# A change to a kernel

A Trainium2 kernel in raw Bass. Each change is traced through the code before it is run; then its result is given, and at the end why.

## The inputs

From the reference program:

~~~python
D_MODEL = 1024
BATCH = 1
SEQ = 256
DEPTH = 1
DEC_BATCH = 8
DEC_SEQ = 4
PAST_LEN = 2048
PAGE_SIZE = 128
ML_H = 4
ML_DK = 128
ML_DV = 128
ML_W = ML_H * ML_DV
MLSTM_CHUNK = 64
GD_H = 4
GD_DK = 128
GD_DV = 128
GD_W = GD_H * GD_DV
GD_CONV_CH = 2 * GD_H * GD_DK + GD_W
CONV_W = 4
GDN_CHUNK = 64
XA_H = 4
XA_DH = 128
XA_W = XA_H * XA_DH
MEM_LEN = 256
N_GROUPS = 4
EXPERTS_PER_GROUP = 4
N_EXPERTS = N_GROUPS * EXPERTS_PER_GROUP
TOP_K_IN_GROUP = 2
D_EXPERT = 512
EPS = 1e-6
IN_SIZES = (ML_H * ML_DK, ML_H * ML_DK, ML_W, ML_H, ML_H, ML_W,
            GD_CONV_CH, GD_H, GD_H, GD_W,
            XA_W,
            D_MODEL, D_MODEL, D_MODEL)
N_IN = sum(IN_SIZES)
kernel_name = 'hybrid_mlstm_gdn_memxattn_hmoe_step'
~~~

The reference program's inputs, by name, type and shape:

~~~text
x_prompt: float32 [1, 256, 1024]
x_sample: float32 [8, 4, 1024]
mem_prompt: float32 [1, 256, 1024]
cache_mem_k: float32 [1, 8, 256, 4, 128]
cache_mem_v: float32 [1, 8, 256, 4, 128]
state_mlstm_C: float32 [1, 8, 4, 128, 128]
state_mlstm_n: float32 [1, 8, 4, 128]
state_mlstm_m: float32 [1, 8, 4]
state_gdn_S: float32 [1, 8, 4, 128, 128]
state_gdn_conv: float32 [1, 8, 3, 1536]
norm_mix: float32 [1, 1024]
w_in: float32 [1, 1024, 7696]
b_igate: float32 [1, 4]
b_fgate: float32 [1, 4]
mlstm_norm: float32 [1, 512]
conv_w: float32 [1, 4, 1536]
a_log: float32 [1, 4]
dt_bias: float32 [1, 4]
gdn_norm: float32 [1, 128]
mem_norm: float32 [1, 1024]
w_mem_kv: float32 [1, 1024, 1024]
w_br_mlstm: float32 [1, 512, 1024]
w_br_gdn: float32 [1, 512, 1024]
w_br_xattn: float32 [1, 512, 1024]
w_out: float32 [1, 1024, 1024]
norm_ffn: float32 [1, 1024]
w_router_group: float32 [1, 1024, 4]
b_router_group: float32 [1, 4]
w_router_expert: float32 [1, 1024, 16]
b_router_expert: float32 [1, 16]
w_exp_gate: float32 [1, 16, 1024, 512]
w_exp_up: float32 [1, 16, 1024, 512]
w_exp_down: float32 [1, 16, 512, 1024]
final_norm: float32 [1024]
~~~

## The kernel

This version passes the check below. Parts that the changes do not touch are left out, as marked.

~~~python
from contextlib import ExitStack
import numpy as np
import concourse.bass as bass
from concourse import mybir
F32 = mybir.dt.float32
I32 = mybir.dt.int32
ALU = mybir.AluOpType
ACT = mybir.ActivationFunctionType
AX = mybir.AxisListType
D = 1024
KD = D // 128
SEQ, NB, DS = 256, 8, 4
NS = NB * DS
T = SEQ + NS
TILES = [(0, 128), (128, 128), (SEQ, NS)]
H, DH = 4, 128
W = H * DH
DA = DH + 1
# ... lines 19 to 21 left out
CCH = 3 * W
NCT = CCH // 128
HIST = CW - 1
MEM = 256
G, EG = 4, 4
E = G * EG
FE = 512
SLOTS = 64
EPS = 1e-6
NEG = -1e30
# ... lines 32 to 38 stand in the diff
O_Q, O_K, O_V = 0, W, 2 * W
O_IF = 3 * W
O_MO = O_IF + 2 * H
O_GQKV = O_MO + W
# ... lines 43 to 46 left out
C_ID, C_NEGP, C_NEGS, C_LVL = 0, 128, 256, 288
# ... lines 48 to 55 left out
C_ALL = C_RST + T
def constants():
# ... lines 58 to 72 left out
    n = np.arange(T)
    t[:, C_RST:C_RST + T] = np.where(n < SEQ, n % L != 0, n % DS != 0)
# ... lines 75 to 78 left out
def build(nc, a, out):
# ... lines 80 to 87 left out
    hT = sb("hT", 128, KD, T)
    brT = [sb(f"brT{j}", 128, H, T) for j in range(3)]
    small = sb("small", 128, SMALL)
    arena = sb("arena", 128, ARENA)
    flag = ctx.enter_context(nc.sbuf_tensor("flag", [1, 1], I32))
    PS = ctx.enter_context(nc.psum_tensor("PS", [128, 8, 512], F32))
    ident = cst[:, C_ID:C_ID + 128]
    at = [0]
    def tiny(*shape):
        n = int(np.prod(shape[1:]))
        v = small[0:shape[0], at[0]:at[0] + n]
        at[0] += n
        assert at[0] <= SMALL
        if len(shape) == 3:
            v = v.rearrange("p (a b) -> p a b", b=shape[2])
        if len(shape) == 4:
            v = v.rearrange("p (a b c) -> p a b c", b=shape[2], c=shape[3])
        return v
    def place(start, *shape):
        n = int(np.prod(shape[1:]))
        assert start + n <= ARENA, (start, shape)
        v = arena[0:shape[0], start:start + n]
        if len(shape) == 3:
            v = v.rearrange("p (a b) -> p a b", b=shape[2])
        if len(shape) == 4:
            v = v.rearrange("p (a b c) -> p a b c", b=shape[2], c=shape[3])
        return v, start + n
    NV = 2 * KD + H + 1 + NB * H
    vecT = tiny(128, NV)
    tailT = tiny(128, NCT, HIST * (NB + 1))
    V_MIX, V_MEM, V_ML, V_GD, V_N0 = 0, KD, 2 * KD, 2 * KD + H, 2 * KD + H + 1
    cwT = tiny(128, NCT, NB * HIST + CW)
    ss = tiny(128, 5)
# ... lines 121 to 127 stand in the diff
    cols = tiny(128, 3, 8, H)
    hs4 = tiny(128, 12, H)
    nst = tiny(128, NB * H + H)
    rst = tiny(128, 3)
    negmax = tiny(128, H)
    psumx = tiny(128, H)
    COL_RS, COL_W, COL_IW, COL_EN, COL_G, COL_B, COL_EG, COL_KD = range(8)
    full = [sem(f"full{b}") for b in range(8)]
# ... lines 136 to 139 left out
    def filled(name):
        b, n = uses[name]
        return full[b], n + 1
    def bank_of(name):
        return PS[:, uses[name][0], :]
    def freed(name):
        return free[uses[name][0]]
# ... lines 147 to 161 left out
    def taken(name):
        b, n = uses[name]
        return free[b], n + 1
# ... lines 165 to 178 left out
    xin, p = place(5828, 128, 5, D)
    memT, p = place(p, 128, KD, MEM)
    junk, p = place(p, 128, D)
    wg, p = place(p, 128, KD, 16)
# ... lines 183 to 199 left out
    num, p = place(p, 128, W)
    Cp, p = place(p, 128, H, DA)
    vblk1, _ = place(p, NS, NB, DA)
    vblk0, _ = place(M0, NS, NB, DA)
    vblk = [vblk0, vblk1]
    sform, p = place(p + NB * DA + NB * NS, 128, 5, H * NS)
    rowG, _ = place(M0 + 5120, H, T)
    nrow, _ = place(M0 + 5408, NB * H + H, 128)
    gtmp, _ = place(M0 + 4608, 128, W)
    rset, _ = place(p - 640, H, T)
    cvT, p = spare(0, 128, NCT, T)
    stmp, _ = spare(p, 128, 2, 4 * T)
# ... lines 212 to 217 left out
    Cs, _ = spare((RING - RING0) * UNIT - H * NB * DA, 128, H, NB, DA)
    qwm, _ = place(M0 + NB * DA, 128, H, NB, NS)
    tails, _ = place(M0, HIST * (NB + 1), CCH)
    mixed, p = place(B0, 128, 2, D)
# ... lines 222 to 224 left out
    mixT, p = place(p, 128, KD, T)
    xq, p = place(A0, 128, 3, W)
    xqT, p = place(p, 128, H, T)
    pr, p = place(p, 128, H, MEM)
    assert p <= B0
    spT, _ = place(A0, 128, 2, NB * 4 * NS)
    hcs, _ = place(A0 + 2 * NB * 4 * NS, 128, 128)
# ... lines 232 to 244 left out
    raw, p = place(A0, 128, 3, W)
    kb, p = place(p, 128, W)
# ... lines 247 to 255 left out
    vn, p = place(p, 128, W)
# ... lines 257 to 260 left out
    vnb[0], _ = place(q, NS, NB, DH)
# ... lines 262 to 266 left out
    x2, p = place(ARENA - 3 * D, 128, 3, D)
    h2p, p = place(0, 128, 3, D)
    h2T, p = place(p, 128, KD, T)
    Pm, p = place(p, 128, 3, E * SLOTS)
    Pw, p = place(p, 128, 3, E * SLOTS)
# ... lines 272 to 278 stand in the diff
    actb, p = place(p, 128, 2, 256)
    actT = [brT[0][:, :, :].rearrange("p a b -> p (a b)")[:, 256 * j:256 * j + 256] for j in range(2)]
    pws = [brT[1][:, :, :].rearrange("p a b -> p (a b)")[:, T * j:T * j + T] for j in range(2)]
    LG = tiny(128, 3, 20)
    oh = tiny(128, 3, 4)
    oh1 = tiny(128, 3, 4)
    oh2 = tiny(128, 3, 4)
    rtmp = tiny(128, 3, 4)
    rt1 = tiny(128, 12, 3)
    msk = tiny(128, 3, E)
    cmb = tiny(128, 3, E)
    rkm = tiny(128, 3, E)
    le4 = tiny(128, 3, E)
    wr = tiny(128, KD, 20)
    scrap = tiny(1, NSCRAP)
    oh3 = tiny(128, 3, 4)
    le12 = tiny(128, 12)
    R0, R1, R2 = (brT[j][0:H] for j in range(3))
    ROW_I, ROW_F, ROW_A, ROW_B = (R0[:, j, :] for j in range(4))
    ROW_Z, ROW_E = R1[:, 0:2, :], R1[:, 2:4, :]
    ROW_RS, ROW_W, ROW_IW, ROW_EN = (R1[:, j, :] for j in range(4))
    ROW_M, ROW_BC, ROW_G, ROW_KD = (R2[:, j, :] for j in range(4))
    ROW_RL, ROW_EG = ROW_BC, ROW_A
    def forms(t):
        if t < 2:
            return qTt, kTt, qwTt, dT, sT
        return [sform[:, j, :] for j in range(5)]
# ... lines 306 to 311 left out
    for name, o in (("q", O_Q), ("k", O_K), ("v", O_V), ("mo", O_MO), ("g0", O_GQKV), ("g1", O_GQKV + W),
                    ("g2", O_GQKV + 2 * W), ("xq", O_XQ), ("gout", O_GOUT)):
        units.append((name, cols_of(w_in, o)))
    for kind, j, n in (("br", 0, 0), ("gate", 0, 0), ("gate", 0, 1), ("gate", 2, 0), ("br", 2, 0), ("gate", 2, 1),
# ... lines 316 to 319 left out
        else:
            units.append((("gate", j, n), cols_of(w_in, O_GATE + j * D + n * 512)))
# ... lines 322 to 324 left out
    unit_no = {name: n for n, (name, _) in enumerate(units)}
# ... lines 326 to 356 left out
        before = slot_before[s_] // RING0 + 1
# ... lines 358 to 374 left out
        return PS[:, g_uses[(kind, j)][0], :]
    def gfull(kind, j):
        return full[g_uses[(kind, j)][0]]
    def gfree(kind, j):
# ... lines 379 to 386 stand in the diff
        def use(name, b):
            uses[name] = (b, count[b])
            if count[b]:
                pe.wait_ge(free[b], count[b])
            count[b] += 1
            return PS[:, b, :]
# ... lines 393 to 395 left out
        pe.transpose(o[:, 0:NV], vrow, ident[0:NV, 0:NV]).then_inc(full[6], 1)
        for j in (3, 4, 0, 1, 2):
            n = NS if j == 2 else 128
            pe.wait_ge(sg("x_norm"), (3, 4, 0, 1, 2).index(j) + 1)
            for hf in range(2):
                o = use(("xT", j, hf), (2 * j + hf) % 6)
                for c in range(4):
                    ins = pe.transpose(o[:, c * n:(c + 1) * n],
                                       xin[0:n, j, 512 * hf + 128 * c:512 * hf + 128 * c + 128],
                                       ident[0:n, 0:n])
                ins.then_inc(full[(2 * j + hf) % 6], 1)
        def samples(o, src, chunks, w, done):
            for k in range(chunks):
                for c in range(4):
                    ins = pe.matmul(o[NS * c:NS * c + NS, 0:128], src[:, k, SEQ:T], w(k)[:, 128 * c:128 * c + 128],
                                    start=(k == 0), stop=(k == chunks - 1))
            ins.then_inc(done, 1)
        def project(name, src, tiles, banks):
            pe.wait_ge(*unit_ready(name))
            for t, b in zip(tiles, banks):
                t0, n = TILES[t]
                o = use((name, t), b)
                if t == 2:
                    samples(o, src, KD, lambda k: unit(name)[:, 512 * k:512 * k + 512], full[b])
                    continue
                for k in range(KD):
                    ins = pe.matmul(o[0:n, :], src[:, k, t0:t0 + n], unit(name)[:, 512 * k:512 * k + 512],
                                    start=(k == 0), stop=(k == KD - 1))
                ins.then_inc(full[b], 1)
            unit_last[name] = (name, tiles[-1])
        pe.wait_ge(*taken(("xT", 4, 1)))
        project("kvK", memT, (0, 1), (0, 1))
        project("kvV", memT, (0, 1), (2, 3))
        pe.wait_ge(*taken(("kvK", 1)))
        for hf in range(2):
            o = use(("KT", hf), 4 + hf)
            for h in range(2):
                for m in range(2):
                    ins = pe.transpose(o[:, 256 * h + 128 * m:256 * h + 128 * m + 128],
                                       memk[:, m, 128 * (2 * hf + h):128 * (2 * hf + h) + 128], ident)
# ... lines 436 to 439 left out
        for c in range(NCT):
            ins = pe.transpose(o[:, c * nr:(c + 1) * nr], crow[:, 128 * c:128 * c + 128], ident[0:nr, 0:nr])
# ... lines 442 to 445 left out
        for j in range(4):
            for k in range(KD):
                ins = pe.matmul(o[32 * j:32 * j + 4, 0:T], wg[:, k, 4 * j:4 * j + 4], hT[:, k, :],
                                start=(k == 0), stop=(k == KD - 1))
        ins.then_inc(full[6], 1)
        for u, name in enumerate(("q", "k", "v", "mo")):
            b0 = 3 * (u % 2)
            project(name, hT, (0, 1, 2), (b0, b0 + 1, b0 + 2))
# ... lines 454 to 456 left out
        for t, (t0, n) in enumerate(TILES):
            for j, r in enumerate(rows8):
                c = (t * 8 + j) * H
                ins = pe.transpose(o[0:n, c:c + H], r[:, t0:t0 + n], ident[0:H, 0:H])
        ins.then_inc(full[7], 1)
        o = use("dec", 6)
        for j, r in enumerate((ROW_IW, ROW_EG)):
            for h in range(H):
# ... lines 465 to 468 left out
                ins = pe.matmul(o[:, c + 4:c + NCH], sel, r[:, SEQ + DS - 1:T:DS], start=False,
                                stop=(j == 1 and h == H - 1), skip_group_check=True)
        ins.then_inc(full[6], 1)
        def masked_rows(name, b, row, t):
            t0, n = TILES[t]
            neg = cst[0:n, C_NEGS:C_NEGS + n] if t == 2 else cst[0:n, C_NEGP:C_NEGP + n]
            o = use(name, b)
            pe.matmul(o[0:n, 0:H * n].rearrange("p (h l) -> p h l", h=H), ident[0:n, 0:n],
                      bc(neg.unsqueeze(1), n, H, n), start=True, stop=False)
            for h in range(H):
                ins = pe.matmul(o[0:n, h * n:(h + 1) * n], cst[0:H, C_SEL + 128 * h:C_SEL + 128 * h + n],
                                row[:, t0:t0 + n], start=False, stop=(h == H - 1))
            ins.then_inc(full[b], 1)
        def turn(name, b, src, n):
            o = use(name, b)
            for h in range(H):
                ins = pe.transpose(o[:, h * n:(h + 1) * n], src[:, 128 * h:128 * h + 128], ident[0:n, 0:n])
            ins.then_inc(full[b], 1)
        def fill(k):
# ... lines 488 to 492 left out
            for kk in range(KD):
                ins = pe.matmul(o[:, 0:T], unit(u)[:, 512 * kk + 128 * c:512 * kk + 128 * c + 128],
                                hT[:, kk, :], start=(kk == 0), stop=(kk == KD - 1))
            ins.then_inc(full[b], 1)
            unit_last[u] = ("cv", k)
# ... lines 498 to 512 stand in the diff
            for h in range(H):
                ins = pe.matmul(o[0:n, h * n:(h + 1) * n], kx[:, h * n:(h + 1) * n], qx[:, h * n:(h + 1) * n],
                                start=True, stop=True)
            ins.then_inc(full[0], 1)
# ... lines 517 to 519 left out
            oo = [use(("num", t, 0), 4), use(("num", t, 1), 5)] if t < 2 else None
            for h in range(H) if t < 2 else ():
                pe.matmul(oo[h // 2][0:n, (h % 2) * DA:(h % 2 + 1) * DA], sx[0:n, h * n:(h + 1) * n],
# ... lines 523 to 526 left out
            if t < 2:
                for c in range(2):
# ... lines 529 to 535 left out
                    for h in range(H):
                        ins = pe.matmul(oo[h // 2][r, (h % 2) * DA:(h % 2 + 1) * DA],
                                        qwx[:, h * n + L * c:h * n + L * c + L], Cp[:, h, :],
# ... lines 539 to 549 left out
            else:
                o = use(("num", t, 0), 4)
                pe.wait_ge(sg("qwm"), 1)
                for h in range(H):
                    pe.matmul(o[NS * h:NS * h + NS, 0:DA], sx[0:n, h * n:(h + 1) * n],
# ... lines 555 to 560 left out
                for h in range(H):
                    pe.wait_ge(sg("vblk"), h + 1)
                    for g, (b0, b1) in enumerate(((0, 3), (3, 6), (6, 8))):
                        bk = (1, 2, 3)[g]
                        o = use(("Cs", h, g), bk)
                        pe.matmul(o[:, 0:(b1 - b0) * DA], k_t[0:n, t, 128 * h:128 * h + 128],
                                  vblk[h % 2][:, b0:b1, :].rearrange("p b v -> p (b v)"),
                                  start=True, stop=True).then_inc(full[bk], 1)
# ... lines 569 to 576 stand in the diff
        def scores(so, b):
            pe.wait_ge(*taken(("KbT", b, 0)))
            pe.wait_ge(*taken(("KbT", b, 1)))
            for h in range(H):
# ... lines 581 to 585 left out
                ins.then_inc(sg("K_read"), 1)
        pe.wait_ge(sg("tailT"), 1)
        for g in range(3):
            o = use(("tail", g), g)
# ... lines 590 to 596 stand in the diff
        for t in range(2):
            t0 = 128 * t
            pe.wait_ge(*taken(("xqT", t)))
# ... lines 600 to 610 stand in the diff
                o = use(("prT", t, m), 4 + m)
                for h in range(H):
                    ins = pe.transpose(o[:, 128 * h:128 * h + 128], pr[:, h, 128 * m:128 * m + 128], ident)
                ins.then_inc(full[4 + m], 1)
# ... lines 615 to 624 left out
        for b in range(NB):
            pe.wait_ge(sg(f"Kb{b % 2}"), 16 * (b // 2 + 1))
            for g in range(2):
                o = use(("KbT", b, g), 2 + g + 2 * (b % 2))
                for h in (2 * g, 2 * g + 1):
                    for m in range(2):
                        ins = pe.transpose(o[:, MEM * (h % 2) + 128 * m:MEM * (h % 2) + 128 * m + 128],
                                           Kb[b % 2][:, m, 128 * h:128 * h + 128], ident)
                ins.then_inc(full[2 + g + 2 * (b % 2)], 1)
            if b == 0:
                project("gout", hT, (2,), (7,))
# ... lines 636 to 640 left out
        for m in range(2):
            ins = pe.transpose(o[:, 128 * m:128 * m + 128], pr[:, 0, 128 * m:128 * m + 128], ident)
# ... lines 643 to 658 left out
        pe.transpose(o[:, 0:128], hcs, ident).then_inc(full[7], 1)
        def merge_part(j, nn, t, x):
# ... lines 661 to 666 left out
            wb_ = lambda k: unit(("br", j))[:, D * k + 512 * nn:D * k + 512 * nn + 512]
            if t == 0 and x == 0:
                pe.wait_ge(*unit_ready(("gate", j, nn)))
            if x < 2:
                for k in range(4 * x, 4 * x + 4):
                    ins = pe.matmul(PS[:, bg, :], hT[:, k, t0:t0 + n], wg_(k), start=(k == 0), stop=(k == KD - 1))
# ... lines 673 to 681 left out
            if x == 3:
                samples(PS[:, bg, :], hT, KD, wg_, full[bg])
# ... lines 684 to 686 left out
        def part_at(t, point):
            for _ in range(PART_AT[t][point]):
                if parts_done[0] < len(PARTS):
                    merge_part(*PARTS[parts_done[0]])
                    parts_done[0] += 1
        parts_done, merges = [0], [0]
# ... lines 693 to 705 stand in the diff
            pe.wait_ge(sg("gq"), 4 * t + 2)
            turn(("kbT", t), 0, kb[0:n, :], n)
            pe.wait_ge(sg("gq"), 4 * t + 3)
            turn(("qT2", t), 1, raw[0:n, 0, :], n)
            pe.wait_ge(sg("gq"), 4 * t + 4)
            turn(("qdT", t), 2, qd[0:n, :], n)
            part_at(t, "forms")
            pe.wait_ge(*taken(("qT2", t)))
            pe.wait_ge(*taken(("qdT", t)))
            for name, b, x in ((("KK", t), 3, kbT), (("QK", t), 4, qT)):
# ... lines 716 to 720 left out
            part_at(t, "KK")
            nl = 2 if t == 2 else LEVELS
            for k in range(nl):
# ... lines 724 to 727 left out
                for h in range(H):
                    ins = pe.matmul(o[0:n, h * n:(h + 1) * n], Ak[k % 2][0:n, h * n:(h + 1) * n],
                                    ident[0:n, 0:n] if k == 0 else Tm[0:n, h * n:(h + 1) * n],
# ... lines 731 to 748 left out
                part_at(t, "level")
# ... lines 750 to 758 left out
            if t < 2:
                for c in range(2):
# ... lines 761 to 765 left out
                    o = use(("vn", t, c), 4)
                    for h in range(H):
                        hc = slice(h * n + L * c, h * n + L * c + L)
                        hv = slice(128 * h, 128 * h + 128)
                        pe.matmul(o[r, hv], Um[0:n, hc], raw[0:n, 2, hv], start=(h == 0), stop=False,
# ... lines 771 to 774 left out
                    part_at(t, "vn")
                    pe.wait_ge(*taken(("vn", t, c)))
                    o = use(("So", t, c), 0)
                    for h in range(H):
                        hv = slice(128 * h, 128 * h + 128)
                        ins = pe.matmul(o[:, hv], kd[r, hv], vn[r, hv], start=True, stop=True)
                    ins.then_inc(full[0], 1)
                    o = use(("go", t, c), 1)
                    for h in range(H):
# ... lines 784 to 787 left out
                        ins = pe.matmul(o[r, hv], QKT[r, hc], vn[r, hv], start=False, stop=(h == H - 1),
                                        skip_group_check=True)
                    ins.then_inc(full[1], 1)
            else:
# ... lines 792 to 798 left out
                for h in range(H):
                    pe.matmul(o[hp[h], 0:DH], Um[0:n, hc[h]], raw[0:n, 2, hv[h]], start=True, stop=False,
# ... lines 801 to 812 left out
                for h in range(H):
                    ins = pe.matmul(o[hp[h], 0:DH], QKT[0:n, hc[h]], vn[0:n, hv[h]], start=False, stop=True,
                                    skip_group_check=True)
                ins.then_inc(full[1], 1)
                for h in range(H):
                    pe.wait_ge(sg("vnb"), h + 1)
                    for g in range(2):
                        bk = (0, 3)[g]
                        o = use(("So2", h, g), bk)
                        pe.matmul(o, kd[0:n, hv[h]], vnb[h % 2][:, 4 * g:4 * g + 4, :].rearrange("p b v -> p (b v)"),
# ... lines 823 to 830 stand in the diff
        pe.wait_ge(*taken(("hbT", 2)))
        def turn_mixed(t, hf):
            pe.wait_ge(sg("mixed"), 3 * hf + t + 1)
            t0, n = TILES[t]
            o = use(("mixT", t, hf), hf)
            if t == 2:
                pe.transpose(o[:, 0:128], mixs[:, hf, :], ident).then_inc(full[hf], 1)
                return
            for c in range(4):
                ins = pe.transpose(o[:, c * n:(c + 1) * n],
                                   mixed[0:n, t, 512 * hf + 128 * c:512 * hf + 128 * c + 128],
                                   ident[0:n, 0:n])
# ... lines 843 to 851 left out
        for t in range(3):
            pe.wait_ge(*taken(("mixT", t, 0)))
            pe.wait_ge(*taken(("mixT", t, 1)))
            for nn in range(2):
                project(("out", nn), mixT, (t,), (2 + (2 * t + nn) % 4,))
        for t, (t0, n) in enumerate(TILES):
            pe.wait_ge(sg("h2p"), t + 1)
            for hf in range(2):
                o = use(("h2T", t, hf), 6 + hf)
                for c in range(4):
                    ins = pe.transpose(o[:, c * n:(c + 1) * n],
                                       h2p[0:n, t, 512 * hf + 128 * c:512 * hf + 128 * c + 128],
                                       ident[0:n, 0:n])
# ... lines 865 to 878 stand in the diff
        o = use("rank", 2)
        for t, (t0, n) in enumerate(TILES):
            for u in range(t + 1):
                ins = pe.matmul(o[0:n, E * t:E * t + E],
                                cst[0:n, C_TRI:C_TRI + n] if u == t else ones[:, 0:n],
                                msk[0:TILES[u][1], u, :], start=(u == 0), stop=(u == t))
        for u, (t0, n) in enumerate(TILES):
            ins = pe.matmul(o[0:1, 3 * E:4 * E], ones[0:n, 0:1], msk[0:n, u, :], start=(u == 0), stop=(u == 2))
        ins.then_inc(full[2], 1)
        def slots_T(p=None):
            for e in range(E // 2):
# ... lines 890 to 895 left out
                for t, (t0, n) in enumerate(TILES):
                    ins = pe.transpose(o[:, t0:t0 + n], Pw[0:n, t, 128 * e:128 * e + 128], ident[0:n, 0:n])
# ... lines 898 to 902 left out
        def group(p, g):
# ... lines 904 to 911 left out
            for pr_ in range(2):
                for e in (2 * pr_, 2 * pr_ + 1):
# ... lines 914 to 920 left out
                    for k in range(KD):
                        for hf in range(2):
                            ins = pe.matmul(o[64 * hf:64 * hf + 64, :], hg[:, k, 64 * e:64 * e + 64],
                                            ring[:, s0:s0 + 2, 512 * k + 256 * hf:512 * k + 256 * hf + 256],
                                            start=(k == 0), stop=(k == KD - 1))
# ... lines 926 to 928 left out
                for e in (2 * pr_, 2 * pr_ + 1):
# ... lines 930 to 932 left out
                    for c in range(2):
                        ins = pe.transpose(o[:, 128 * c:128 * c + 128], actb[:, e % 2, 128 * c:128 * c + 128], ident)
# ... lines 935 to 941 left out
                for nn in range(2):
                    o = gbank("dn", 2 * pr_ + nn)
                    for c in range(4):
                        hf, cc = c // 2, c % 2
                        for x in range(2):
                            w = ring[:, gslot(("d", 2 * pr_ + x)), D * c + 512 * nn:D * c + 512 * nn + 512]
# ... lines 948 to 962 left out
        with pe.Fori(0, G) as g:
            group(0, g)
        pe.wait_ge(sg("flag"), 1)
        most = pe.value_load(flag[0:1, 0:1], min_val=0, max_val=T)
        with pe.If(most > SLOTS):
            with pe.Fori(1, PASSES) as p:
                pe.wait_ge(sg("Pm"), p + 1)
                slots_T(p)
                with pe.Fori(0, G) as g:
                    group(p, g)
    @block.sync
    def _(sp):
# ... lines 975 to 977 left out
        for x, n in ((a["norm_mix"][0], KD), (a["mem_norm"][0], KD), (a["mlstm_norm"][0], H),
# ... lines 979 to 984 left out
        for j, (t0, n) in enumerate(TILES):
# ... lines 986 to 996 left out
        def load_group(p, g, first):
            for u, (kind, e) in enumerate(G_UNITS):
                if first and G_SLOTS[u % RING] >= RING0 and u < RING:
                    if u == 0:
                        sp.wait_ge(*filled(("hbT", 2)))
# ... lines 1002 to 1025 left out
        with sp.Fori(1, G) as g:
            load_group(0, g, False)
        sp.wait_ge(sg("flag"), 1)
        most = sp.value_load(flag[0:1, 0:1], min_val=0, max_val=T)
        with sp.If(most > SLOTS):
            with sp.Fori(1, PASSES) as p:
                load_group(p, 0, False)
                with sp.Fori(1, G) as g:
                    load_group(p, g, False)
        for t, (t0, n) in enumerate(TILES):
            y = out["y_prompt"][0, t0:t0 + n, :] if t < 2 else out["y_sample"].rearrange("b s d -> (b s) d")
            sp.wait_ge(sg("y"), t + 1)
            sp.dma_start(y, x2[0:n, t, :]).then_inc(sg("y_out"), 16)
        sp.wait_ge(sg("y_out"), 48)
    @block.gpsimd
    def _(pool):
# ... lines 1042 to 1051 stand in the diff
        pool.dma_start(crow[0:NB * HIST, :], a["state_gdn_conv"][0].rearrange("b s c -> (b s) c")) \
            .then_inc(sg("crow_in"), 16)
        pool.dma_start(crow[NB * HIST:, :], a["conv_w"][0]).then_inc(sg("crow_in"), 16)
        pool.dma_start(wr[:, :, 0:G], a["w_router_group"][0].rearrange("(p c) n -> p c n", c=KD)).then_inc(sg("wr_in"), 16)
        pool.dma_start(wr[:, :, G:20], a["w_router_expert"][0].rearrange("(p c) n -> p c n", c=KD)).then_inc(sg("wr_in"), 16)
# ... lines 1057 to 1066 left out
        pool.dma_start(out["m_s"][0].rearrange("b h -> h b"), ROW_M[:, SEQ + DS - 1:T:DS], allow_slow_non_contiguous=True).then_inc(sg("m_out"), 16)
# ... lines 1068 to 1084 left out
        pool.wait_ge(*filled(("haT", 2)))
# ... lines 1086 to 1098 left out
        for h in range(H):
            if h == 2:
                pool.wait_ge(*filled(("raw", 2, 2)))
# ... lines 1102 to 1111 left out
        pool.wait_ge(*filled(("hbT", 2)))
        for t, (t0, n) in enumerate(TILES):
# ... lines 1114 to 1116 left out
        pool.dma_start(gfin, a["final_norm"].partition_broadcast(128)).then_inc(sg("gfin_in"), 16)
# ... lines 1118 to 1120 left out
    def _(act):
# ... lines 1122 to 1124 left out
        for i, j in enumerate((3, 4, 0, 1, 2)):
# ... lines 1126 to 1128 left out
            astep(run(rstd[0:n, j:j + 1], ss[0:n, j:j + 1], ACT.Ln, scale=1.0 / D, bias=EPS))
# ... lines 1130 to 1148 left out
        act.wait_ge(sg("small_in"), 16 * 9)
        astep(run(bias4[:, 4:5], bias4[:, 3:4], ACT.Exp))
        act.wait_ge(*filled("gates"))
        run(ROW_B, bank_of("gates")[96:100, 0:T], ACT.Exp, scale=-1.0).then_inc(sg("rowB"), 1)
# ... lines 1153 to 1155 left out
        for t, (t0, n) in enumerate(TILES):
            rows_out("q", t, q_t, 1.0)
        for t, (t0, n) in enumerate(TILES):
# ... lines 1159 to 1166 left out
        for t, (t0, n) in enumerate(TILES):
# ... lines 1168 to 1177 left out
        for t, (t0, n) in enumerate(TILES):
            qx, kx, qwx, dx, sx = forms(t)
# ... lines 1180 to 1183 left out
            act.wait_ge(*filled(("dl", t)))
# ... lines 1185 to 1190 left out
            ins.then_inc(freed(("dl", t)), 1)
# ... lines 1192 to 1195 left out
            if t:
                act.wait_ge(*filled(("haT", t - 1)))
            if t == 2:
                act.wait_ge(*filled(("num", t, 0)))
                for h in range(H):
                    ins = run(num[0:n, DH * h:DH * h + DH], bank_of(("num", t, 0))[n * h:n * h + n, 0:DH], ACT.Copy)
            for g in range(2) if t < 2 else ():
                act.wait_ge(*filled(("num", t, g)))
                ins = run(num[0:n, 256 * g:256 * g + 256].rearrange("p (h v) -> p h v", h=2),
                          bank_of(("num", t, g))[0:n, 0:2 * DA].rearrange("p (h v) -> p h v", h=2)[:, :, 0:DH],
# ... lines 1206 to 1212 left out
        act.wait_ge(*filled(("haT", 2)))
# ... lines 1214 to 1222 left out
        for g in range(3):
            if g == 0:
                act.wait_ge(*filled(("haT", 2)))
            copy_out(("tail", g), tails[:, 512 * g:512 * g + 512], bank_of(("tail", g))[0:HIST * (NB + 1), :])
        act.wait_ge(sg("conv"), 3)
        for t, (t0, n) in enumerate(TILES):
            rows_out("xq", t, xq, QSCALE)
# ... lines 1230 to 1233 left out
        for t, (t0, n) in enumerate(TILES):
            copy_out(("xqT", t), xqT[:, :, t0:t0 + n],
                     bank_of(("xqT", t))[:, 0:H * n].rearrange("p (h l) -> p h l", h=H))
        for i in range(2):
# ... lines 1238 to 1241 left out
            for h in range(H):
                name = ("xs", i, h // 2)
# ... lines 1244 to 1275 left out
            parts_done[0] += 1
            if x >= 2:
                merge_out(j, nn, t)
        def part_at(t, point):
            for _ in range(PART_AT[t][point]):
# ... lines 1281 to 1289 stand in the diff
                copy_out(("raw", t, g), raw[0:n, g, :], bank_of(("raw", t, g))[0:n, :], wait=False)
            act.preload_act_table_set("natural_log_exp_and_others")
            act.wait_ge(sg("gss"), t + 1)
            astep(run(hs4[0:n, 0:2, :], hs4[0:n, 0:2, :], ACT.Ln, bias=EPS))
            run(hs4[0:n, 2:4, :], hs4[0:n, 0:2, :], ACT.Exp, scale=-0.5).then_inc(sg("gss_r"), 1)
            act.preload_act_table_set("exp_and_others")
            part_at(t, "raw")
# ... lines 1297 to 1305 left out
            part_at(t, "forms")
            part_at(t, "KK")
            for k in range(1, 2 if t == 2 else LEVELS):
                copy_out(("X", t, k), Xm[0:n, 0:H * n], bank_of(("X", t, k))[0:n, 0:H * n])
                part_at(t, "level")
            copy_out(("wT", t), kbT[:, 0:H * n], bank_of(("wT", t))[:, 0:H * n], scale=-1.0)
            if t < 2:
                for c in range(2):
                    r = slice(L * c, L * c + L)
                    copy_out(("vn", t, c), vn[r, :], bank_of(("vn", t, c))[r, :])
                    part_at(t, "vn")
                    act.wait_ge(*filled(("go", t, c)))
                    copy_out(("go", t, c), Xm[r, :], bank_of(("go", t, c))[r, :], wait=False)
            else:
                act.wait_ge(*filled("vn2"))
                for h in range(H):
                    ins = run(vn[0:n, DH * h:DH * h + DH], bank_of("vn2")[n * h:n * h + n, 0:DH], ACT.Copy)
# ... lines 1323 to 1327 left out
                for h in range(H):
                    part_at(t, "vn")
            part_at(t, "hb")
# ... lines 1331 to 1343 left out
        def rms_x2(t, n, where):
            astep(run(where[0:n, :], x2[0:n, t, :], ACT.Square, accum_out=rst[0:n, t:t + 1]))
            astep(run(rst[0:n, t:t + 1], rst[0:n, t:t + 1], ACT.Ln, scale=1.0 / D, bias=EPS))
            run(rst[0:n, t:t + 1], rst[0:n, t:t + 1], ACT.Exp, scale=-0.5).then_inc(sg("rst"), 1)
        act.preload_act_table_set("natural_log_exp_and_others")
        for t, (t0, n) in enumerate(TILES):
# ... lines 1350 to 1355 left out
        def slots_out(p=None):
            for e in range(E // 2):
                b, k = uses[("PwT", e)] if p is None else t_order(e, p)
                act.wait_ge(full[b], k + 1)
                run(PwT[:, e, :], PS[:, b, 0:T], ACT.Copy).then_inc(free[b], 1)
# ... lines 1361 to 1393 left out
        for t, (t0, n) in enumerate(TILES):
# ... lines 1395 to 1397 left out
    def _(dve):
        tt, ts, stt = dve.tensor_tensor, dve.tensor_scalar, dve.scalar_tensor_tensor
        cp = dve.tensor_copy
# ... lines 1401 to 1405 left out
        cp(vecT, bank_of("vec")[:, 0:NV]).then_inc(freed("vec"), 1)
        for i, j in enumerate((3, 4, 0, 1, 2)):
            n = NS if j == 2 else 128
            dve.wait_ge(sg("rstd"), i + 1)
            ts(xin[0:n, j, :], xin[0:n, j, :], rstd[0:n, j:j + 1], None, ALU.mult).then_inc(sg("x_norm"), 1)
# ... lines 1411 to 1423 left out
        dve.wait_ge(sg("small_in"), 16 * 9)
# ... lines 1425 to 1463 left out
        for t, (t0, n) in enumerate(TILES):
# ... lines 1465 to 1473 left out
        for t, (t0, n) in enumerate(TILES):
# ... lines 1475 to 1482 left out
        for t, (t0, n) in enumerate(TILES):
# ... lines 1484 to 1488 left out
        for t, (t0, n) in enumerate(TILES):
# ... lines 1490 to 1501 left out
        for t, (t0, n) in enumerate(TILES):
            qx, kx, qwx, dx, sx = forms(t)
# ... lines 1504 to 1508 left out
            if t == 1:
                dve.wait_ge(*filled(("num", 0, 1)))
            cp(qwx[:, 0:H * n], bank_of(("qwT", t))[:, 0:H * n]).then_inc(freed(("qwT", t)), 1)
            dve.wait_ge(*taken(("dl", t)))
# ... lines 1513 to 1525 left out
            if t < 2:
                update(t, 0)
                update(t, 1)
                if t == 1:
                    cp(nst[:, NB * H:], Cp[:, :, DH]).then_inc(sg("Cp"), 1)
            else:
                dve.wait_ge(sg("Cs_in"), 16 * H)
                dstep(cp(Cs[:, :, :, DH], vecT[:, V_N0:V_N0 + NB * H].rearrange("p (b h) -> p h b", h=H)))
                dve.wait_ge(*filled(("num", 1, 1)))
# ... lines 1535 to 1545 left out
                for h in range(H):
# ... lines 1547 to 1555 left out
                    cp(nst[:, h:NB * H:H], Cs[:, h, :, DH]).then_inc(sg("Cs"), 1)
            dve.wait_ge(sg("num_in"), t + 1)
            if t < 2:
                for g in range(2):
                    cp(hs4[0:n, 0, 2 * g:2 * g + 2],
                       bank_of(("num", t, g))[0:n, 0:2 * DA].rearrange("p (h v) -> p h v", h=2)[:, :, DH]) \
                        .then_inc(freed(("num", t, g)), 1)
                dve.wait_ge(*taken(("num", t, 1)))
            else:
                for h in range(H):
                    ins = cp(hs4[0:n, 0, h:h + 1], bank_of(("num", t, 0))[n * h:n * h + n, DH:DA])
                ins.then_inc(freed(("num", t, 0)), 1)
            dve.wait_ge(*taken(("num", t, 0)))
# ... lines 1569 to 1580 left out
            tt(num[0:n, :], num[0:n, :], mo[0:n, t, :], ALU.mult).then_inc(sg("ha"), 1)
            dve.wait_ge(*filled(("haT", t)))
            tt(brT[0][:, :, t0:t0 + n], bank_of(("haT", t))[:, 0:H * n].rearrange("p (h l) -> p h l", h=H),
               bc(vecT[:, V_ML:V_ML + H].unsqueeze(2), 128, H, n), ALU.mult).then_inc(freed(("haT", t)), 1)
        dve.wait_ge(*taken(("haT", 2)))
# ... lines 1586 to 1593 left out
        for g in range(3):
            for j in range(CW - 1):
                for c in range(4 * g, 4 * g + 4):
                    w = cwT[:, c, NB * HIST + j:NB * HIST + j + 1]
                    xp = cin[:, c, j:j + SEQ]
                    xs = cis[:, c, :].rearrange("p (b s) -> p b s", b=NB)[:, :, j:j + DS]
# ... lines 1600 to 1627 left out
        for i in range(2):
            for g in range(2):
                dve.wait_ge(*filled(("xs", i, g)))
# ... lines 1631 to 1636 left out
            dve.wait_ge(*taken(("xs", i, 1)))
# ... lines 1638 to 1642 left out
            cp(prT[:, 1, :], bank_of(("prT", i, 1))).then_inc(freed(("prT", i, 1)), 1)
# ... lines 1644 to 1658 left out
        ts(pr[:, 0, :], pr[:, 0, :], psumx[:, 0:1], None, ALU.mult).then_inc(sg("pr"), 1)
# ... lines 1660 to 1698 left out
        for t, (t0, n) in enumerate(TILES):
            dve.wait_ge(*taken(("raw", t, 2)))
# ... lines 1701 to 1725 left out
            cp(kbT[:, 0:H * n], bank_of(("kbT", t))[:, 0:H * n]).then_inc(freed(("kbT", t)), 1)
            dve.wait_ge(*filled(("qdT", t)))
            cp(qdT[:, 0:H * n], bank_of(("qdT", t))[:, 0:H * n]).then_inc(freed(("qdT", t)), 1)
            dve.wait_ge(*taken(("dG", t)))
            dve.wait_ge(*filled(("KK", t)))
            tt(AT[0:n, 0:H * n], bank_of(("KK", t))[0:n, 0:H * n], dG[0:n, 0:H * n], ALU.mult) \
                .then_inc(freed(("KK", t)), 1)
# ... lines 1733 to 1770 left out
            if t < 2:
                for c in range(2):
                    ch = 2 * t + c
                    part_at(t, "vn")
# ... lines 1775 to 1784 left out
            else:
# ... lines 1786 to 1792 left out
                def masked_values(h):
                    if h >= 2:
                        dve.wait_ge(*filled(("So2", h - 2, 1)))
                    tt(vnb[h % 2], bc(vn[0:n, 128 * h:128 * h + 128].unsqueeze(1), n, NB, DH),
# ... lines 1797 to 1799 left out
                for h in range(H):
# ... lines 1801 to 1811 left out
                    part_at(t, "vn")
            part_at(t, "hb")
# ... lines 1814 to 1817 left out
            dstep(tt(heads(kb[0:n, :]), heads(Xm[0:n, :]), wide(s4(7)), ALU.mult))
            tt(kb[0:n, :], kb[0:n, :], gout[0:n, t, :], ALU.mult).then_inc(sg("hb"), 1)
            dve.wait_ge(*filled(("hbT", t)))
            ts(brT[1][:, :, t0:t0 + n], bank_of(("hbT", t))[:, 0:H * n].rearrange("p (h l) -> p h l", h=H),
               vecT[:, V_GD:V_GD + 1], 0.5, ALU.mult, ALU.mult).then_inc(freed(("hbT", t)), 1)
        while parts_done[0] < len(PARTS):
            part()
        def mixed_out(t, hf):
            t0, n = TILES[t]
            dve.wait_ge(*filled(("mixT", t, hf)))
            ts(mixT[:, 4 * hf:4 * hf + 4, t0:t0 + n],
# ... lines 1829 to 1837 left out
        def scale_x2(t):
            n = TILES[t][1]
            dve.wait_ge(sg("rst"), t + 1)
            ts(h2p[0:n, t, :].rearrange("p (c f) -> p f c", c=KD), x2[0:n, t, :].rearrange("p (f c) -> p f c", c=KD),
               rst[0:n, t:t + 1], None, ALU.mult).then_inc(sg("h2p"), 1)
        for t, (t0, n) in enumerate(TILES):
# ... lines 1844 to 1858 left out
        for t, (t0, n) in enumerate(TILES):
            for hf in range(2):
                dve.wait_ge(*filled(("h2T", t, hf)))
                tt(h2T[:, 4 * hf:4 * hf + 4, t0:t0 + n],
# ... lines 1863 to 1874 stand in the diff
        flat = lambda x: x.rearrange("p t e -> p (t e)")
        w4 = lambda x: bc(x.unsqueeze(2), 128, 3, 4)
        def best(o, x, m):
            dstep(dve.tensor_reduce(m, x, AX.X, ALU.max))
# ... lines 1879 to 1881 left out
        best(oh, LG[:, :, 0:G], rt1[:, 0, :])
        tt(rtmp, LG[:, :, 0:G], w4(rt1[:, 0, :]), ALU.subtract).then_inc(sg("lge"), 1)
        le = LG[:, :, G:20]
        lesel = rkm[:, :, 0:4]
        for g in range(G):
# ... lines 1887 to 1897 left out
        dstep(ts(rt1[:, 6, :], rt1[:, 5, :], 1.0, None, ALU.add))
# ... lines 1899 to 1905 left out
        for g in range(G):
# ... lines 1907 to 1912 left out
        for t, (t0, n) in enumerate(TILES):
            dstep(stt(rkm[0:n, t, :], bank_of("rank")[0:n, E * t:E * t + E], 1.0, msk[0:n, t, :], ALU.add, ALU.mult))
        dstep(dve.tensor_reduce(rt1[0:1, 11, 0:1], bank_of("rank")[0:1, 3 * E:4 * E], AX.X, ALU.max))
        cp(flag[0:1, 0:1], rt1[0:1, 11, 0:1]).then_inc(sg("flag"), 1)
        mark(freed("rank"), 1)
        def choices(p):
# ... lines 1919 to 1924 left out
            then(ts(le4, rkm, -1.0, None, ALU.add))
# ... lines 1926 to 1937 left out
        def group(p, g):
# ... lines 1939 to 1943 left out
            for pr_ in range(2):
# ... lines 1945 to 1959 left out
                cp(outp[:, 512:1024], gbank("dn", 2 * pr_ + 1)).then_inc(gfree("dn", 2 * pr_ + 1), 1)
# ... lines 1961 to 1977 left out
        with dve.If(most > SLOTS):
            with dve.Fori(1, PASSES) as p:
                for e in (2, 3):
                    dve.wait_ge(*moved("dn", e, p - 1, G - 1))
                dve.wait_ge(*moved("y", 11, p - 1, G - 1))
                ts(rkm, rkm, -float(SLOTS), None, ALU.add).then_inc(sg("shift"), 1)
# ... lines 1984 to 1989 left out
        for t, (t0, n) in enumerate(TILES):
# ... lines 1991 to 2016 left out
~~~

## The check

Each version is built for the chip and then run in the instruction-level simulator with its race detector on. The run must end, and the outputs must be finite and agree with the reference within bounds. A version can fail by a data race, a semaphore race, a deadlock, NaN or inf, wrong values, a read of memory that it has not written, or a refusal by the build. The simulator fills memory that was never written with NaN and refuses most reads of bytes that still belong to an earlier tile.

## Change 1, to the kernel above

~~~diff
--- before.py
+++ after.py
@@ -32,7 +32,7 @@
 RING, UNIT = 6, 4096
 RING0 = 4
 NSCRAP = 40
-ARENA, SMALL = 19056, 1600
+ARENA, SMALL = 19056, 1620
 QSCALE = DH ** -0.5
 PASSES = -(-T // SLOTS)
 LEVELS = 6
@@ -121,7 +121,7 @@
     rstd = tiny(128, 5)
     gffn = tiny(128, KD)
     bias4 = tiny(H, 5)
-    brt = tiny(20, 1)
+    brb = tiny(128, 20)
     m0 = tiny(H, NB)
     dec = tiny(128, H, NCH)
     gl = tiny(128, H, NCH)
@@ -272,7 +272,6 @@
     PwT, p = place(p, 128, E // 2, T)
     hg, p = place(p, 128, KD, 4 * SLOTS)
     assert p <= ARENA - 3 * D
-    lgT, _ = place(3 * D + KD * T, 20, T)
     gfin = hT[:, :, :].rearrange("p a b -> p (a b)")[:, 0:D]
     outp, p = place(3 * D, 128, D)
     ea, p = place(p, 128, 2, 256)
@@ -379,8 +378,8 @@
         return free[g_uses[(kind, j)][0]]
     FILL = [[[0], [1], [2], [3], [4]], [[5], [6], [7], [], [8]], [[9], [], [10], [11], [], []]]
     PARTS = [(j, nn, t, x) for j in (0, 2) for nn in range(2) for t in range(3) for x in ((0, 1, 2) if t < 2 else (3,))]
-    PART_AT = [{"raw": 3, "forms": 1, "KK": 1, "level": 1, "vn": 1, "hb": 1}] * 2 + \
-        [{"raw": 1, "forms": 1, "KK": 1, "level": 1, "vn": 1, "hb": 1}]
+    PART_AT = [{"raw": 2, "forms": 2, "KK": 1, "level": 1, "vn": 1, "hb": 1}] * 2 + \
+        [{"raw": 2, "forms": 0, "KK": 1, "level": 1, "vn": 0, "hb": 1}]
     block = ctx.enter_context(nc.Block())
     @block.tensor
     def _(pe):
@@ -498,15 +497,18 @@
         def fill_at(t, point):
             for k in FILL[t][point]:
                 fill(k)
-        for t, (t0, n) in enumerate(TILES):
-            qx, kx, qwx, dx, sx = forms(t)
+        def first_forms(t):
+            n = TILES[t][1]
             pe.wait_ge(*taken(("q", t)))
             turn(("qT", t), 0, q_t[0:n, t, :], n)
             pe.wait_ge(*taken(("k", t)))
             turn(("kT", t), 1, k_t[0:n, t, :], n)
+            masked_rows(("dl", t), 3, ROW_RL, t)
+        first_forms(0)
+        for t, (t0, n) in enumerate(TILES):
+            qx, kx, qwx, dx, sx = forms(t)
             pe.wait_ge(sg("qw"), t + 1)
             turn(("qwT", t), 2, q_t[0:n, t, :], n)
-            masked_rows(("dl", t), 3, ROW_RL, t)
             fill_at(t, 0)
             pe.wait_ge(*taken(("kT", t)))
             o = use(("sc", t), 0)
@@ -569,8 +571,11 @@
                     fill_at(t, 2 + h)
             if t < 2:
                 fill_at(t, 4)
+                first_forms(t + 1)
+            else:
+                project("xq", hT, (0,), (2,))
             pe.wait_ge(sg("ha"), t + 1)
-            turn(("haT", t), 0, num[0:n, :], n)
+            turn(("haT", t), 5, num[0:n, :], n)
         pe.wait_ge(sg("nst"), 1)
         o = use("nT", 3)
         pe.transpose(o[0:NB * H + H, 0:128], nst, ident).then_inc(full[3], 1)
@@ -590,7 +595,7 @@
             for c in range(4):
                 ins = pe.transpose(o[0:HIST * (NB + 1), 128 * c:128 * c + 128], tailT[:, 4 * g + c, :], ident)
             ins.then_inc(full[g], 1)
-        project("xq", hT, (0, 1, 2), (2, 3, 4))
+        project("xq", hT, (1, 2), (3, 4))
         for t, (t0, n) in enumerate(TILES):
             pe.wait_ge(*taken(("xq", t)))
             turn(("xqT", t), t % 2, xq[0:n, t, :], n)
@@ -600,11 +605,13 @@
             if t == 0:
                 pe.wait_ge(*taken(("KT", 1)))
             for g in range(2):
-                o = use(("xs", t, g), 2 + g)
+                bk = 2 + g - 2 * t
+                o = use(("xs", t, g), bk)
                 for h in (2 * g, 2 * g + 1):
                     ins = pe.matmul(o[:, MEM * (h % 2):MEM * (h % 2) + MEM], xqT[:, h, t0:t0 + 128], KT[:, h, :],
                                     start=True, stop=True)
-                ins.then_inc(full[2 + g], 1)
+                ins.then_inc(full[bk], 1)
+        for t in range(2):
             project("gout", hT, (t,), (7,))
             pe.wait_ge(sg("pr"), t + 1)
             for m in range(2):
@@ -693,13 +700,16 @@
         pe.wait_ge(*taken("hcsT"))
         pe.wait_ge(sg("rowG"), 1)
         pe.wait_ge(sg("cvT"), 3)
-        for t, (t0, n) in enumerate(TILES):
+        def turn_raw(t):
+            t0, n = TILES[t]
             for g in range(3):
                 o = use(("raw", t, g), g)
                 for c in range(4):
                     ins = pe.transpose(o[0:n, 128 * c:128 * c + 128], cvT[:, 4 * g + c, t0:t0 + n], ident)
                 ins.then_inc(full[g], 1)
             masked_rows(("dG", t), 3, rowG, t)
+        turn_raw(0)
+        for t, (t0, n) in enumerate(TILES):
             part_at(t, "raw")
             pe.wait_ge(sg("gq"), 4 * t + 1)
             turn(("kT2", t), 4, raw[0:n, 1, :], n)
@@ -823,8 +833,10 @@
                                   start=True, stop=True).then_inc(full[bk], 1)
                     part_at(t, "vn")
             part_at(t, "hb")
+            if t < 2:
+                turn_raw(t + 1)
             pe.wait_ge(sg("hb"), t + 1)
-            turn(("hbT", t), 2, kb[0:n, :], n)
+            turn(("hbT", t), 4, kb[0:n, :], n)
         while parts_done[0] < len(PARTS):
             merge_part(*PARTS[parts_done[0]])
             parts_done[0] += 1
@@ -865,14 +877,11 @@
                 ins.then_inc(full[6 + hf], 1)
         pe.wait_ge(*taken(("h2T", 2, 1)))
         pe.wait_ge(sg("wr_in"), 32)
-        o = use("lgT", 0)
-        for k in range(KD):
-            ins = pe.matmul(o[0:20, 0:T], wr[:, k, :], h2T[:, k, :], start=(k == 0), stop=(k == KD - 1))
-        ins.then_inc(full[0], 1)
-        pe.wait_ge(*taken("lgT"))
         o = use("lg", 1)
         for t, (t0, n) in enumerate(TILES):
-            ins = pe.transpose(o[0:n, 20 * t:20 * t + 20], lgT[0:20, t0:t0 + n], ident[0:20, 0:20])
+            for k in range(KD):
+                ins = pe.matmul(o[0:n, 20 * t:20 * t + 20], h2T[:, k, t0:t0 + n], wr[:, k, :],
+                                start=(k == 0), stop=(k == KD - 1))
         ins.then_inc(full[1], 1)
         pe.wait_ge(sg("msk"), 1)
         pe.wait_ge(sg("ones"), 1)
@@ -1042,10 +1051,11 @@
         small_in = sg("small_in")
         nsm = 0
         for dst, src in ((bias4[:, 0:1], a["b_igate"][0]), (bias4[:, 1:2], a["b_fgate"][0]),
-                         (bias4[:, 2:3], a["dt_bias"][0]), (bias4[:, 3:4], a["a_log"][0]),
-                         (brt[0:G, :], a["b_router_group"][0]), (brt[G:20, :], a["b_router_expert"][0])):
+                         (bias4[:, 2:3], a["dt_bias"][0]), (bias4[:, 3:4], a["a_log"][0])):
             pool.dma_start(dst, src.rearrange("(n a) -> n a", a=1)).then_inc(small_in, 16)
             nsm += 1
+        pool.dma_start(brb[:, 0:G], a["b_router_group"][0].partition_broadcast(128)).then_inc(small_in, 16)
+        pool.dma_start(brb[:, G:20], a["b_router_expert"][0].partition_broadcast(128)).then_inc(small_in, 16)
         pool.dma_start(rset, a["table"][0:H, C_RST:C_ALL]).then_inc(small_in, 16)
         pool.dma_start(m0, a["state_mlstm_m"][0].rearrange("b h -> h b"), allow_slow_non_contiguous=True).then_inc(small_in, 16)
         pool.dma_start(gffn, a["norm_ffn"][0].rearrange("(p c) -> p c", c=KD)).then_inc(small_in, 16)
@@ -1281,9 +1291,7 @@
                 if parts_done[0] < len(PARTS):
                     part()
         for t, (t0, n) in enumerate(TILES):
-            if t:
-                act.wait_ge(*filled(("hbT", t - 1)))
-            else:
+            if t == 0:
                 act.wait_ge(*filled("hcsT"))
             for g in range(3):
                 act.wait_ge(*filled(("raw", t, g)))
@@ -1863,12 +1871,10 @@
                    bank_of(("h2T", t, hf))[:, 0:4 * n].rearrange("p (c l) -> p c l", c=4),
                    bc(gffn[:, 4 * hf:4 * hf + 4].unsqueeze(2), 128, 4, n), ALU.mult) \
                     .then_inc(freed(("h2T", t, hf)), 1)
-        dve.wait_ge(*filled("lgT"))
-        ts(lgT[0:20, :], bank_of("lgT")[0:20, 0:T], brt, None, ALU.add).then_inc(freed("lgT"), 1)
         dstep(dve.memset(LG, 0.0))
         dve.wait_ge(*filled("lg"))
         for t, (t0, n) in enumerate(TILES):
-            ins = cp(LG[0:n, t, :], bank_of("lg")[0:n, 20 * t:20 * t + 20])
+            ins = tt(LG[0:n, t, :], bank_of("lg")[0:n, 20 * t:20 * t + 20], brb[0:n, :], ALU.add)
         ins.then_inc(freed("lg"), 1)
         dve.wait_ge(*taken("lg"))
         first = cst[:, C_FIRST:C_FIRST + 3 * EG]
~~~

### Trace

1. The diff, in order.
 - `SMALL` goes 1600 to 1620.
 - `brt = tiny(20, 1)` becomes `brb = tiny(128, 20)`.
 - The `lgT` buffer is removed.
 - `PART_AT` is recounted.
 - `first_forms` now issues qT (bank 0), kT (bank 1) and dl (bank 3) for tile t+1 before the `ha` wait.
 - haT moves from bank 0 to bank 5, and xq tile 0 is projected early into bank 2.
 - The later xq projection covers only tiles 1 and 2, in banks 3 and 4.
 - xs uses banks 2, 3 for t=0 and 0, 1 for t=1, with its loop split from gout.
 - `turn_raw(t + 1)` is issued before the `hb` wait, and hbT moves from bank 2 to bank 4.
 - Router logits are multiplied straight into lg (bank 1).
 - Two broadcast DMAs load `brb`.
 - The ACT wait on hbT(t-1) is dropped.
 - DVE adds `brb` while reading lg.

2. `SMALL` and `brb`. The tiny allocation grows by 20 - 1 = 19 columns and the limit by 20, so the assert holds if it held before. The growth is 80 bytes per partition; the full SBUF total depends on left-out lines and is not formed.

3. Does the `small_in` count still reach 16*9? There are 4 loop DMAs, 2 broadcasts, then rset, m0 and gffn: 9 DMAs, 144. The old count was 6 + 3 = 9. `partition_broadcast(128)` writes 128 rows of 4 and of 16 columns, which together cover `brb`. DVE waits `16 * 9` long before reading it. That closes.

4. `PART_AT`. `PARTS` holds 2*2*(3+3+1) = 28 entries. ACT's loop has 5 level calls and 2 vn calls for t<2, so the old count is 3+1+1+5+2+1 = 13 and the new one 2+2+1+5+2+1 = 13. After two tiles 26 are done, and the two at "raw" of t=2 finish them. The dropped vn parts at t=2 cost nothing. PE lines around its level call are left out; all engines use one table.

5. `first_forms(t+1)`. Can qTt, kTt or dT be overwritten while tile t is being read? Tiles 0 and 1 share them. The new transposes follow tile t's score and num matmuls on the PE queue, and the Trainium skill (TensorE page) states that matmuls start and complete in program order. A `full` increment for qT(1) therefore comes after PE's reads of tile 0's forms. DVE's read of dT(0) to form sT(0) precedes the num matmul that reads sT(0), hence also dl(1)'s fill. ACT's rewrite of num is still held by its `filled(("haT", t - 1))`.

6. haT in bank 5. At t=0, `use(("haT", 0), 5)` waits until num(0,1) is freed; DVE frees it in its hs4 copy, before it produces `ha`. num(1,1) then waits for haT(0), freed by DVE's multiply into brT[0]. At t=2 num uses only bank 4, and haT(2) waits for haT(1). No cycle arises there.

7. xq tile 0 in bank 2. At t=2 the Cs loop uses `bk = (1, 2, 3)[g]`, the last in bank 2 being Cs(3,1). `project("xq", hT, (0,), (2,))` waits for that to be freed, which DVE's Cs update does, and fills bank 2. PE goes on to haT(2) in bank 5, nT in bank 3, then the tails. Who frees bank 2 after xq(0)? The printed consumer is ACT's `rows_out("xq", t, xq, QSCALE)`.

8. Running the tails on PE: `o = use(("tail", g), g)` for g = 0, 1, 2 takes banks 0, 1, 2. Inside `use`, `if count[b]: pe.wait_ge(free[b], count[b])` needs every earlier use of that bank freed. For g=2, `count[2]` now includes xq(0), so PE waits at tail(2) until xq(0) is released. Before the change xq was projected after the tails, so the last holder of bank 2 here was Cs(3,1), freed by DVE.

9. Running the same stretch on ACT: after `act.wait_ge(*filled(("haT", 2)))`, the loop `for g in range(3)` does `copy_out(("tail", g), ...)`. Other calls pass `wait=False` after an explicit fill wait, so the default waits for the bank to be filled. ACT copies tail(0) and tail(1), then stops on the fill of tail(2). Only after this loop come `act.wait_ge(sg("conv"), 3)` and the loop holding `rows_out("xq", t, ...)`.

10. Could another line release xq(0) earlier? `rows_out` is the ACT helper also used for q, and the printed xq call is the only release shown. The Trainium skill (architecture page) gives each engine its own instruction stream and program counter, so ACT does not reach the later xq copy past its blocked wait. PE cannot fill tail(2) past its own wait either. The cycle is PE at tail(2) waiting for `free[2]` from ACT's xq(0) copy, and ACT waiting for tail(2)'s fill from PE. It holds on every schedule.

11. xs banks. xs(0) takes 2, 3 and xs(1) takes 0, 1, where xqT(0), xqT(1) and xqT(2) were; PE waits `taken(("xqT", t))` for the first two, and `use` waits until the bank is freed. Never reached, and no further conflict shows.

12. `turn_raw(t+1)` with the dropped ACT wait. Does ACT overwrite `raw` under a reader? The last PE reads of raw tile t are the vn matmuls, earlier on the same in-order queue than the raw transposes whose `full` ACT awaits. ACT's later writes of hs4 follow `gss`, which DVE raises for t+1 after its hb work. hbT in bank 4 follows vn(t,1), freed by ACT, and kT2(t+1) waits for hbT's release. The left-out DVE lines 1701 to 1725 keep this from being fully checked.

13. Router. `h2T[:, k, t0:t0 + n]` as stationary and `wr[:, k, :]` as moving operand give an [n, 20] output. Three groups share bank 1 in disjoint columns and each finishes before the next starts, so the bit clearing does no harm. The DVE add has one PSUM and one SBUF input, and LG is zeroed first.

14. Weighing: the router, bias and part changes close on printed lines; the raw overlap closes as far as shown. The bank 2 cycle between xq(0) and tail(2) does not depend on timing, and it is met before attention, the delta-net part or the router run. The forecast is that PE and ACT stop for ever there.

Verdict before the run: it deadlocks (chance of passing: 3 in 100).

### Result

The version deadlocked.

~~~text
DeadlockException: Deadlock detected!
simulate(): machine quiescent with 20 timeline(s) still parked — deadlock:
  core 0 I-3319: parked on SemWait { wait: SyncWait { sync_type: semaphore, id: 104, ant_name: Some("full4"), wait_mode: sem_ge_imm, wait_value: Some(8), wait_reg: None }, receive_overhead_ns: 0 }
  core 0 I-3633: parked on SemWait { wait: SyncWait { sync_type: semaphore, id: 110, ant_name: Some("free2"), wait_mode: sem_ge_imm, wait_value: Some(18), wait_reg: None }, receive_overhead_ns: 8 }
  core 0 I-3906: parked on SemWait { wait: SyncWait { sync_type: semaphore, id: 102, ant_name: Some("full2"), wait_mode: sem_ge_imm, wait_value: Some(18), wait_reg: None }, receive_overhead_ns: 8 }
  core 0 I-4921: parked on SemWait { wait: SyncWait { sync_type: semaphore, id: 108, ant_name: Some("free0"), wait_mode: sem_ge_imm, wait_value: Some(14), wait_reg: None }, receive_overhead_ns: 7 }
[cut]
~~~

## Why change 1 failed

Another version passed the same check. Against the failing version:

~~~diff
--- before.py
+++ after.py
@@ -573,7 +573,7 @@
                 fill_at(t, 4)
                 first_forms(t + 1)
             else:
-                project("xq", hT, (0,), (2,))
+                project("xq", hT, (0,), (6,))
             pe.wait_ge(sg("ha"), t + 1)
             turn(("haT", t), 5, num[0:n, :], n)
         pe.wait_ge(sg("nst"), 1)
~~~

In the last tile PE runs `project("xq", hT, (0,), (2,))`, so xq tile 0 holds bank 2. The tails follow with `o = use(("tail", g), g)`; for g = 2, `use` waits until every earlier bank-2 use is freed, xq(0) included. ACT releases xq(0) in `rows_out("xq", t, xq, QSCALE)`, which stands after its tail loop. That loop's `copy_out(("tail", g), ...)` needs tail(2) filled. PE therefore waits for ACT and ACT for PE.

The message fits. `full2` at 18 (I-3906) is likely ACT waiting for tail(2), and `free2` at 18 (I-3633) likely another engine waiting for tail(2) to be copied out. PE's own wait, one lower, would then be among the cut lines. The message names no engine, and the full bank count needs left-out lines.

The repair puts xq(0) in bank 6, which no tail takes, so the cycle is cured, not hidden. In the earlier kernel xq was projected after the tails. The deciding rule comes from the code: in-order waits on two queues. The Trainium skill (architecture page) gives each engine its own instruction stream, meeting only through semaphores, so a chip would hang too (not run).

The trace in hindsight. The forecast was right. Steps 7 to 10 decided it: bank 2 held by xq(0), tail(2) behind it, and ACT's release behind tail(2). Step 10 rested partly on the left-out body of `rows_out` and of `copy_out`; the parked `full2` and `free2` waits fit it, and the repair, which moves only xq(0)'s bank and passes, bears it out. Step 12 was left open on the DVE lines; the version that differs only in xq(0)'s bank passes, which settles `turn_raw`, the dropped hbT wait, the new part counts and the router for the simulator only. The trace named no second fault.

To carry over. When a matmul is issued earlier into a PSUM bank, check that the engine which frees that bank does so before it waits for the next fill of the same bank.
